# A change to a kernel

A Trainium2 kernel in raw Bass. Each change is traced through the code before it is run; then its result is given, and at the end why.

## The inputs

From the reference program:

~~~python
D_MODEL = 1024
BATCH = 1
SEQ = 512
DEPTH = 2
N_MIXERS = 2
N_NSA_LAYERS = (DEPTH + 1) // 2
N_HGRN_LAYERS = DEPTH // 2
NSA_HEADS = 16
NSA_KV_GROUPS = 4
NSA_GROUP_SIZE = NSA_HEADS // NSA_KV_GROUPS
NSA_HEAD_DIM = D_MODEL // NSA_HEADS
NSA_Q_DIM = NSA_HEADS * NSA_HEAD_DIM
NSA_KV_DIM = NSA_KV_GROUPS * NSA_HEAD_DIM
NSA_IN_DIM = NSA_Q_DIM + 6 * NSA_KV_DIM + 3 * NSA_HEADS
CMP_BLOCK = 32
CMP_STRIDE = 16
SEL_BLOCK = 64
N_SELECT = 8
WINDOW = 512
Q_BLOCK = 32
FORCED_SCORE = 1.0e4
REL_BUCKETS = 32
REL_MAX_DISTANCE = 1024
HGRN_EXPAND = 128
HGRN_HEADS = D_MODEL // HGRN_EXPAND
HGRN_KEY_DIM = HGRN_EXPAND
HGRN_VALUE_DIM = D_MODEL // HGRN_HEADS
HGRN_F_DIM = HGRN_HEADS * HGRN_KEY_DIM
HGRN_IN_DIM = 2 * HGRN_F_DIM + 2 * D_MODEL
HGRN_CHUNK = 32
MOE_GROUPS = 4
MOE_EXPERTS_PER_GROUP = 4
MOE_EXPERTS = MOE_GROUPS * MOE_EXPERTS_PER_GROUP
MOE_TOP_K = 2
MOE_FF = 512
MOE_ROW_BLOCK = 128
NORM_EPS = 1e-6
HEAD_DIM = 64
D_FF = 2752
A_HEADS = 6
A_WIDTH = 384
def setup_inputs(seed=0):
    out = dict(first_inputs(seed))
    for name, value in second_inputs(seed + 1).items():
        if name != "x":
            out[name + "_2"] = value
    return out
def setup_inputs(seed=0):
    import zlib
    import numpy as np
    out = dict(_drawn_inputs(seed))
    spreads = {}
    factors = {'norm_g': 3.33,
     'nsa_q_gain': 8.0,
     'nsa_k_gain': 8.0,
     'nsa_cmp_pe': 6.578,
     'hgrn_lower_bounds': 7.655,
     'hgrn_out_gain': 6.9,
     'ffn1_norm_2': 3.292,
     'rwkv_a0_2': 2.866,
     'rwkv_k_k_2': 8.0,
     'rwkv_k_a_2': 4.81,
     'rwkv_ln_w_2': 5.805,
     'rwkv_ln_b_2': 8.0,
     'rwkv_vres_mu_2': 44.427,
     'rwkv_v0_2': 67.989,
     'dsa_kv_norm_2': 8.0,
     'ffn2_norm_2': 4.671,
     'final_norm_2': 22.117}
    for name, (base, spread) in spreads.items():
        noise = np.random.default_rng([zlib.crc32(name.encode()), seed]).standard_normal(out[name].shape)
        drawn = base * np.exp(spread * noise) if base else spread * noise
        out[name] = jnp.asarray(drawn.astype(out[name].dtype))
    for name, factor in factors.items():
        out[name] = (out[name] * factor).astype(out[name].dtype)
    return out
~~~

## The kernel

This version passes the check below. Parts that the changes do not touch are left out, as marked.

~~~python
from contextlib import ExitStack
from itertools import chain
import numpy as np
import concourse.bass as bass
from concourse import mybir
ALU = mybir.AluOpType
ACT = mybir.ActivationFunctionType
F32 = mybir.dt.float32
F32R = mybir.dt.float32r
I32 = mybir.dt.int32
AX = mybir.AxisListType.X
NEG = -1.0e30
# ... lines 13 to 16 left out
ARENA = 26240
AEND = ARENA - 2048
NB = 23
NE = 16
# ... lines 21 to 51 left out
    def mark(self, *key):
        self.n += self.step
        if key:
            self.table[key] = self.n
        return self.sem, self.step
    def also(self, *key):
        self.table[key] = self.n
    def at(self, *key):
        return self.sem, self.table[key] if self.final else 0
# ... lines 61 to 63 left out
    def wait_ge(self, sem, value):
        if value > self.known.get(id(sem), 0):
            self.known[id(sem)] = value
            self.e.wait_ge(sem, value)
    def chain(self):
        self.wait_ge(self.sem, self.n)
# ... lines 70 to 83 left out
    def take(self, key, *ends):
        i = self.n % len(self.bufs)
        self.n += 1
        self.place[key], self.before_it[key], self.ends[i] = i, self.ends[i], ends
        return self.bufs[i]
    def buf(self, key):
        return self.bufs[self.place.get(key, 0)]
    def before(self, key):
        return [signal.at(*event) for signal, *event in self.before_it[key]]
# ... lines 93 to 97 left out
def by_pairs(x):
    return x.rearrange("p (b a) -> p a b", a=2)
def in_halves(x):
    return x.rearrange("p (a b) -> p a b", a=2)
# ... lines 102 to 114 left out
def build(nc, T, out):
    ctx = ExitStack()
    with ctx:
        def sb(name, shape, dt=F32):
            return ctx.enter_context(nc.sbuf_tensor(name, shape, dt))
        def sem(name):
            return ctx.enter_context(nc.semaphore(name))
        def both(name, n):
            with nc.sbuf_tensor(name, [128, n], F32) as a:
                pass
            return a, sb(name + "_r", [128, n], F32R)
        slot_bufs = [sb(f"slot{i}", [128, SLOT])[:, :] for i in range(NSLOT)]
        xT = sb("xT", [128, 8, 512])
# ... lines 128 to 130 left out
        small = sb("small", [128, NSMALL])
        const = sb("const", [128, NCONST])
        masks = sb("masks", [128, 7, 128], I32)
        modv = sb("modv", [128, 4, 24])
# ... lines 135 to 141 stand in the diff
        skew = nc.dram_tensor("skew", (16, 128 * 641), F32).ap()
        hrow = nc.dram_tensor("hrow", (512, 1024), F32).ap()
        yrow = [nc.dram_tensor(f"yrow{i}", (NG * 128, 1024), F32).ap() for i in range(2)]
        pe, act, dve, pool = (Engine(sem(f"{n}_done")) for n in ("pe", "act", "dve", "pool"))
        sp = Engine(sem("sp_none"))
# ... lines 147 to 165 left out
        slots = ring(list(zip(slot_bufs, weights_in)))
# ... lines 167 to 172 left out
            def take(self, key, *ends):
                return all_banks.take((self.stage, key), *ends)
            def buf(self, key):
                return all_banks.buf((self.stage, key))
            def before(self, key):
                return all_banks.before((self.stage, key))
# ... lines 179 to 201 left out
        def sm(name, a=0, b=None):
            o, w = SOFF[name]
            return small[:, o + a:o + (w if b is None else b)]
# ... lines 205 to 207 left out
        ident, ones, blk = cn("ident"), cn("ones"), cn("blk")
        eps, geps, ceps, qeps = tiny[:, 0:1], tiny[:, 1:2], tiny[:, 2:3], tiny[:, 3:4]
        cond, corners = tiny[:, 8:16], which[:, 0:1]
# ... lines 211 to 223 left out
        def tiles_job(src, kt=8, n=4):
            return (src, n * kt * 128, [(j * kt * 128 + k * 128, min(4, kt - k) * 128) for j in range(n)
                                        for k in range(0, kt, 4)])
        def halves_job(src, order=(1, 0)):
# ... lines 228 to 230 left out
        def fetch(s, key, src, cols, *ends):
            buf, arrived = slots.take(key, *ends)
            for end in slots.before(key):
                sp.wait_ge(*end)
            s.dma_start(buf[:, 0:cols], src).then_inc(*arrived.mark(*key))
# ... lines 236 to 246 left out
        def cut_hi(a, c, i):
# ... lines 248 to 251 left out
            src, arrived = slots.buf((c.name, "job", j))
            act.wait_ge(*arrived.at(c.name, "job", j))
# ... lines 254 to 256 left out
            a.activation(hi[:, 0:w], src[:, off:off + w], ACT.Copy).then_inc(*act.mark(c.name, "hi", i))
        def cut_lo(v, c, i):
# ... lines 259 to 262 left out
            src, _ = slots.buf((c.name, "job", j))
# ... lines 264 to 267 left out
        def lin3_pe(p, c, ps, pieces, name, count, rh, rl, end, kt=8, ready=None, first=0, stacked=False):
# ... lines 269 to 310 left out
        def tok3_pe(p, c, ps, pieces, name, width, rh, rl, end, ready=None):
# ... lines 312 to 344 left out
        def rms_act(a, name, ps, m, dst, bias=None, split=False):
# ... lines 346 to 360 left out
        def rms_dve(v, name, m, dst, gain, bias=None, lo=None):
# ... lines 362 to 364 left out
            def whole(k):
# ... lines 366 to 372 left out
                if lo is not None and bias is not None:
                    dve.chain()
                    v.tensor_scalar(b, b, bias[:, k:k + 1], None, ALU.add).then_inc(*dve.mark(name, "whole", k))
# ... lines 376 to 418 left out
        def norm_col_pe(p, m, ps):
# ... lines 420 to 427 left out
            t.then_inc(*pe.mark(n, "col"))
        def norm_col_act(a, m, ps):
            n = m.name
            act.wait_ge(*pe.at(n, "col"))
# ... lines 432 to 440 left out
        def norm_row_pe(p, m, ps):
# ... lines 442 to 446 left out
            p.matmul(bank, ones, m.diag.rearrange("p a b -> p (a b)"), start=True, stop=True, skip_group_check=True) \
                .then_inc(*pe.mark(n, "row"))
        def norm_row_act(a, m, ps):
            n = m.name
            act.wait_ge(*pe.at(n, "row"))
            a.activation(rs_row, ps.buf((n, "row")), ACT.Copy).then_inc(*act.mark(n, "row"))
        def group_pe(p, key, ps, mat, sq):
            bank = ps.take((*key, "ssq"), (act, *key, "root"))
            for e in ps.before((*key, "ssq")):
                pe.wait_ge(*e)
            pe.wait_ge(*act.at(*key, "sq"))
            p.matmul(bank[:, 0:sq.shape[-1]], mat, sq, start=True, stop=True, skip_group_check=True) \
                .then_inc(*pe.mark(*key, "ssq"))
        def group_act(a, key, ps, src, sq, rs, n):
            a.activation(sq, src, ACT.Square).then_inc(*act.mark(*key, "sq"))
# ... lines 462 to 464 left out
        def group_dve(v, key, dst, src, rs, gain):
# ... lines 466 to 468 left out
            if gain is None:
                v.tensor_tensor(dst, src, rs, ALU.mult).then_inc(*dve.mark(*key, "normed"))
            else:
                v.scalar_tensor_tensor(out=dst, in0=src, scalar=gain, in1=rs, op0=ALU.mult, op1=ALU.mult) \
                    .then_inc(*dve.mark(*key, "normed"))
        def factors_pe(p, bank, sq, count, at):
            for i in at:
                for t4 in range(4):
                    o = 2 * (t4 * count + i)
# ... lines 478 to 540 stand in the diff
        pre.slices = [(arena[:, 4096 + i * SLOT:4096 + (i + 1) * SLOT], weights_in[NSLOT + i]) for i in range(4)]
        ar = Arena(20480)
        pre.sq, pre.rs, pre.tmp = [ar.f(512), ar.f(512)], ar.f(512), [ar.f(512), ar.f(512)]
        arow = arena[:, ARENA - 1152:ARENA - 640]
        pre.rrow, pre.OH, pre.tbl = ar.f(640), ar.f(640), ar.f(16)
        pre.z = arena[:, 0:4096].rearrange("p (k t) -> p k t", k=8)
        pre.ps = Banks("pre")
        pre.cuts = None
        def pre_sp(s, cuts):
# ... lines 550 to 556 stand in the diff
            fetch_job(s, cuts, 1)
            for dst, src in ((small[:, EARLY:], T["small"][:, EARLY:]), (masks[:, :, :], T["masks"]),
                             (pre.OH[0:33, :], T["onehot"]), (pre.tbl[0:33, :], T["tbl"])):
                s.dma_start(dst, src).then_inc(*inputs_in.mark("all"))
# ... lines 561 to 572 left out
        def pre_row_pe(p):
            pe.wait_ge(*inputs_in.at("all"))
            for hf in range(2):
                bank = pre.ps.take(("row", hf), (dve, "pre", "row", hf))
                for e in pre.ps.before(("row", hf)):
                    pe.wait_ge(*e)
                p.matmul(bank[0:16, 0:320], pre.tbl[0:33, :], pre.OH[0:33, hf * 320:hf * 320 + 320], start=True,
                         stop=True, skip_group_check=True).then_inc(*pe.mark("pre", "row", hf))
        def pre_act(a, cuts):
            act.wait_ge(*consts_in.at("all"))
            act.wait_ge(*dve.at("pre", "consts"))
            a.activation(cond, sm("c"), ACT.Silu).then_inc(*act.mark("cond"))
            act.wait_ge(*x_in.at("all"))
            for k in range(8):
                if k > 1:
                    act.wait_ge(*pe.at("pre", "ssq", k - 2))
# ... lines 589 to 596 stand in the diff
            for k in range(8):
                act.wait_ge(*dve.at("pre", "z", k))
                a.activation(hTr[:, k, :], pre.z[:, k, :], ACT.Identity, scale=Acol[:, 0, k:k + 1], bias=modv[:, 0, k:k + 1]) \
                    .then_inc(*act.mark("pre", "h", k))
        def pre_dve(v, cuts, lo):
            v.memset(eps, 1e-6).then_inc(*dve.mark())
            v.memset(geps, 64e-5).then_inc(*dve.mark())
            v.memset(qeps, 64e-6).then_inc(*dve.mark())
# ... lines 605 to 611 stand in the diff
            dve.wait_ge(*act.at("pre", "root"))
            v.reciprocal(pre.rs, pre.rs).then_inc(*dve.mark())
# ... lines 614 to 621 stand in the diff
            def whole(k):
                if k > 1:
                    dve.wait_ge(*dve.at("pre", "lo", k - 2))
                v.tensor_scalar(pre.tmp[k % 2], pre.z[:, k, :], Acol[:, 0, k:k + 1], modv[:, 0, k:k + 1], ALU.mult, ALU.add) \
# ... lines 626 to 632 left out
        def pre_row_dve(v):
            for hf in range(2):
                dve.wait_ge(*pe.at("pre", "row", hf))
                v.tensor_copy(pre.rrow[0:16, hf * 320:hf * 320 + 320], pre.ps.buf(("row", hf))[0:16, 0:320]) \
                    .then_inc(*dve.mark("pre", "row", hf))
        nsa = Stage("nsa")
        ar = Arena()
        ar.at = 8192
        nsa.hl = Arena().r(8, 512)
        nsa.q = ar.f(8, 512)
        nsa.ks, nsa.kw = ar.f(2, 512), ar.f(2, 512)
        nsa.vt = ar.f(4, 512)
        nsa.gate = ar.f(4, 48)
        nsa.kcmp, nsa.vcmp = ar.f(2, 32), ar.f(2, 4, 64)
        nsa.hid = ar.f(4, 32)
        nsa.pev = ar.f(2)
        nsa.qr, nsa.qs, nsa.qneg = ar.f(8, 4, 2), ar.f(8, 4, 2), ar.f(8, 4, 2)
        mark = ar.at
        nsa.kcf, nsa.vcf = ar.f(1056), ar.f(1056)
        nsa.kc, nsa.vc = (x[:, 0:1024].rearrange("p (a b) -> p a b", a=2) for x in (nsa.kcf, nsa.vcf))
        nsa.raw = [[ar.f(512), ar.f(512)] for _ in range(2)]
        nsa.cmpw = ar.f(2, 32, 64)
        nsa.csq, nsa.crs = (nsa.kcf[:, i:i + 64].rearrange("p (a b) -> p a b", a=2) for i in (0, 64))
        nsa.cuts = Cuts("nsa", [tiles_job(T["nsa"][i]) for i in range(4)]
                        + [tiles_job(T["nsa"][5][:, 0:1024], n=1), rows_job(T["nsa"][4], 512)])
        nsa.ps = Banks("nsa")
        def bias_skew(s, side):
            sp.wait_ge(*bias_row_out.at("all"))
            s.dma_start(bass.AP(skew.tensor, 8 * side * 82048, [[82048, 8], [641, 128], [1, 640]]),
                        bass.AP(rdram.tensor, 8 * side * 640, [[640, 8], [0, 128], [1, 640]])).then_inc(*skewed[side].mark("all"))
        def bias_load(s, side):
            sp.wait_ge(*skewed[side].at("all"))
            s.dma_start(Rb[:, 8 - 8 * side:16 - 8 * side, :],
                        bass.AP(skew.tensor, 8 * side * 82048 + 127, [[640, 128], [82048, 8], [1, 512]])) \
                .then_inc(*bias_in[side].mark("all"))
        def nsa_norm(i):
            dst = (nsa.ks if i < 2 else nsa.kw)[:, i % 2, :] if i < 4 else nsa.q[:, i - 4, :]
            return dst, sm("k_gain", 1, 2) if i < 2 else sm("k_gain", 2, 3) if i < 4 else sm("q_gain")
        def nsa_proj_sp(s):
            fetch_job(s, nsa.cuts, 2)
            sp.wait_ge(*dve.at("pre", "row", 1))
            s.dma_start(rdram, pre.rrow[0:16, :]).then_inc(*bias_row_out.mark("all"))
# ... lines 675 to 677 left out
            sp.wait_ge(*dve.at("pre", "lo", 7))
            sp.wait_ge(*pe.at("ada col", 0, 0))
            s.dma_start(nsa.cmpw.rearrange("p a b c -> p (a b c)"), T["cmp1"]).then_inc(*cmp_in.mark("all"))
            for j in range(4, 6):
# ... lines 682 to 689 stand in the diff
                for e in nsa.ps.before(("q sums", i)):
# ... lines 691 to 708 stand in the diff
                    pe.wait_ge(*e)
                pe.wait_ge(*act.at("nsa", "hid", 1, 1))
                p.matmul(bank[:, 0:31], sm("w2k"), nsa.hid[:, aa, 0:31], start=True, stop=True, skip_group_check=True) \
                    .then_inc(*pe.mark("nsa", "kcmp", aa))
                bank = nsa.ps.take(("vcmp", aa), (dve, "nsa", "vcmp", aa))
                for e in nsa.ps.before(("vcmp", aa)):
                    pe.wait_ge(*e)
                for z in range(4):
                    half = z % 2
                    t = p.matmul(bank[32 * z:32 * z + 31, 0:64], nsa.hid[:, 2 + aa, 0:31], sm("w2v", half * 64, half * 64 + 64),
                                 start=True, stop=True, skip_group_check=True)
                t.then_inc(*pe.mark("nsa", "vcmp", aa))
            pieces = iter(range(len(nsa.cuts.pieces)))
            lin3_pe(p, nsa.cuts, nsa.ps, pieces, ("nsa", "raw"), 4, hTr, nsa.hl, lambda i: (act, "nsa", "raw", i),
                    ready=lambda k: dve.at("pre", "lo", k))
            pre_row_pe(p)
            for i in range(12):
                lin3_pe(p, nsa.cuts, nsa.ps, pieces, ("nsa", "proj", i), 1, hTr, nsa.hl,
                        lambda _: (act, "nsa", "norm", i, "sq"))
                if 0 < i < 5:
                    group_pe(p, ("nsa", "norm", i - 1), nsa.ps, blk, nsa.raw[(i - 1) % 2][0])
# ... lines 730 to 743 stand in the diff
            pe.wait_ge(*act.at("nsa", "sigmoid"))
            for t4 in range(4):
# ... lines 746 to 751 stand in the diff
            for i in range(4):
                cut_hi(a, c, 2 * i + 3)
                cut_hi(a, c, 2 * i + 4)
                act.wait_ge(*pe.at("nsa", "raw", i))
                a.activation(in_halves((nsa.kc if i < 2 else nsa.vc)[:, i % 2, :]), by_pairs(nsa.ps.buf(("nsa", "raw", i))),
                             ACT.Copy).then_inc(*act.mark("nsa", "raw", i))
            def squares(i):
                sq, bank = in_halves(nsa.raw[i % 2][0]), by_pairs(nsa.ps.buf(("nsa", "proj", i, 0)))
                act.wait_ge(*pe.at("nsa", "proj", i, 0))
                if i < 4:
                    a.activation(in_halves(nsa_norm(i)[0]), bank, ACT.Copy).then_inc(*act.mark())
                else:
                    a.activation(in_halves(nsa_norm(i)[0]), bank, ACT.Identity, scale=nsa_norm(i)[1]).then_inc(*act.mark())
# ... lines 765 to 767 left out
            def root(i):
                if i < 4:
# ... lines 770 to 773 left out
                    a.activation(rs, nsa.ps.buf(("nsa", "norm", i, "ssq")), ACT.Sqrt, scale=1.0 / 64, bias=eps) \
                        .then_inc(*act.mark("nsa", "norm", i, "root"))
                else:
                    act.wait_ge(*pe.at("nsa", "q sums", i))
                    a.activation(nsa.qr[:, i - 4].rearrange("p a b -> p (a b)"), nsa.ps.buf(("q sums", i))[:, 0:8], ACT.Sqrt,
                                 bias=qeps).then_inc(*act.mark("nsa", "q root", i))
            for i in range(12):
                cut_hi(a, c, 2 * i + 11)
                if i > 1:
# ... lines 783 to 794 stand in the diff
            cut_hi(a, c, 35)
            for aa in range(2):
                act.wait_ge(*pe.at("nsa", "kcmp", aa))
                a.activation(nsa.kcmp[:, aa, 0:31], nsa.ps.buf(("kcmp", aa))[:, 0:31], ACT.Copy) \
                    .then_inc(*act.mark("nsa", "kcmp", aa))
            for aa in range(2):
# ... lines 801 to 814 stand in the diff
                act.wait_ge(*pe.at("nsa", "v"))
                a.activation(nsa.vt[:, t4, :], nsa.ps.buf(("nsa", "v", t4)), ACT.Copy).then_inc(*act.mark("nsa", "v", t4))
        def nsa_proj_dve(v):
            c = nsa.cuts
            dve.wait_ge(*inputs_in.at("all"))
            for buf, of in ((nsa.kcf, "pe_k"), (nsa.vcf, "pe_v")):
                v.tensor_copy(buf[:, 1024:1056], sm(of)).then_inc(*dve.mark())
# ... lines 822 to 826 left out
            def norm(i):
                dst, gain = nsa_norm(i)
                group_dve(v, ("nsa", "norm", i), dst, dst, nsa.raw[i % 2][1], gain)
# ... lines 830 to 839 stand in the diff
            cut_lo(v, c, 35)
            for aa in range(2):
                dve.wait_ge(*pe.at("nsa", "vcmp", aa))
                dve.wait_ge(*dve.at("nsa", "vcmp zero"))
                for z in range(4):
                    zs = slice(32 * z, 32 * z + 31)
                    v.tensor_copy(nsa.vcmp[zs, aa, z, :], nsa.ps.buf(("vcmp", aa))[zs, 0:64]) \
                        .then_inc(*dve.mark("nsa", "vcmp", aa))
            cut_lo(v, c, 36)
# ... lines 849 to 862 stand in the diff
                dve.wait_ge(*pe.at("nsa", "v"))
                v.tensor_copy(nsa.vt[:, t4, :], nsa.ps.buf(("nsa", "v", t4))).then_inc(*dve.mark("nsa", "v", t4))
        ar.at = mark
        att = Stage("att")
        att.units = [(tile, qt) for tile in range(8) for qt in range(4)]
        att.raw, att.cmp = wbuf[:, 2048:2304], wbuf[:, 3840:4096]
        att.rows = [by_branch(x) for x in (wbuf[:, 2304:2816], wbuf[:, 2816:3840], ar.f(1536), ar.f(2048))]
        att.turned = [ar.f(1536), ar.f(2048)]
        att.st = [ar.f(24) for _ in range(4)]
        att.rooted = [wbuf[:, i * 1024:i * 1024 + 1024].rearrange("p (a b) -> p a b", a=2) for i in range(2)]
        att.ps = banks(0, 1, 2, 3, 4, 5)
        att.ada = banks(6)
        att.out = banks(7)
        att.lo = arena_r[:, 8192:12288].rearrange("p (k t) -> p k t", k=8)
# ... lines 877 to 881 left out
        def att_gates(tile, b):
            h = att_head(tile, 0)
            return nsa.gate[:, :, h * 3 + b:h * 3 + b + 13:12]
# ... lines 885 to 892 left out
        def att_turned(u):
# ... lines 894 to 899 stand in the diff
            def scores(u):
# ... lines 901 to 904 left out
                for b in (1, 2):
                    keys = nsa.ks if b == 1 else nsa.kw
                    for half, rows in enumerate(halves):
# ... lines 908 to 942 left out
            def values(u):
                tile, qt = att.units[u]
                if qt == 0:
                    att.out.take(tile, (dve, "att", "o lo", tile))
# ... lines 947 to 956 left out
                for b in (1, 2):
                    pe.wait_ge(*act.at("att", "turned", u, b if qt > 1 else 0, 1))
                    for k in range(qt + 1):
                        for half, rows in enumerate(halves):
# ... lines 961 to 965 left out
            n = len(att.units)
# ... lines 967 to 988 stand in the diff
                for half in range(2):
                    i = 2 * (b - 1) + half
                    act.wait_ge(*dve.at("att", "biased", u, b, half))
                    a.activation(pb[:, half], pb[:, half], ACT.Exp, scale=-1.0, bias=c[:, i:i + 1],
# ... lines 993 to 1018 left out
                    a.activation(hTr[:, tile, :], att.out.buf(tile), ACT.Copy).then_inc(*act.mark("att", "o hi", tile))
# ... lines 1020 to 1025 stand in the diff
                    exps(s, 1)
                if 0 <= t < n:
# ... lines 1028 to 1040 left out
                    cut_hi(a, cuts, 0)
                    cut_hi(a, cuts, 1)
# ... lines 1043 to 1056 stand in the diff
                pb, c = att.rows[qt][:, b - 1], att.st[qt]
                w = (qt + 1) * 128
# ... lines 1059 to 1069 left out
            def cmp_bias(u):
                tile = att.units[u][0]
                c = att.st[0]
                dve.wait_ge(*bias_in[tile // 4].at("all"))
# ... lines 1074 to 1096 left out
            def scale(u):
# ... lines 1098 to 1109 left out
                for b in (1, 2):
                    gates = att_gates(tile, b)[:, qt, :]
# ... lines 1112 to 1125 left out
                    dve.wait_ge(*act.at("att", "o hi", tile))
                    v.tensor_tensor(att.lo[:, tile, :], att.out.buf(tile), hTr[:, tile, :].bitcast(F32), ALU.subtract) \
                        .then_inc(*dve.mark("att", "o lo", tile))
            n = len(att.units)
# ... lines 1130 to 1135 stand in the diff
                    bias(s, 2)
                    if att.units[s][1] == 0:
# ... lines 1138 to 1140 left out
                if s == n:
                    cut_lo(v, cuts, 0)
# ... lines 1143 to 1153 stand in the diff
                pool.wait_ge(*bias_in[tile // 4].at("all"))
                pool.wait_ge(*act.at("nsa", "q root", tile + 4))
# ... lines 1156 to 1191 left out
        def res_dve(v, m, gate, moe):
            edge(dve, m.name)
            route_early_dve(v, moe)
            for i in range(8):
# ... lines 1196 to 1201 left out
                v.scalar_tensor_tensor(out=in_halves(xT[:, i, :]), in0=by_pairs(m.ps.buf((m.name, "out", i))),
                                       scalar=gate[:, i:i + 1],
                                       in1=in_halves(xT[:, i, :]), op0=ALU.mult, op1=ALU.add).then_inc(*dve.mark(m.name, "out", i))
# ... lines 1205 to 1270 left out
        def moe_sp(s, m):
            n = m.name
            def rows(*t4s):
                for t4 in t4s:
                    sp.wait_ge(*m.row_end(t4, 1))
                    s.dma_start(hrow[t4 * 128:t4 * 128 + 128, :], m.rows[:, t4, :]).then_inc(*tokens_out.mark(n, "all"))
            expert = {}
            def load(b, i):
                dst, arrived = m.w.take((b, i), (act, n, "hi", b, i, 3), (dve, n, "lo", b, i, 3))
                for e in m.w.before((b, i)):
                    sp.wait_ge(*e)
                which = bass.ds(expert[b] + NE * m.l, 1) if b in expert else slice(NE * m.l + b, NE * m.l + b + 1)
                src = T["moe"][which, i, :, :].rearrange("a p c -> (a p) c")
                s.dma_start(dst, src).then_inc(*arrived.mark(n, "w", b, i))
            def up(b):
                if b == NE:
                    sp.wait_ge(*dve.at(n, "experts"))
# ... lines 1288 to 1293 left out
            for i, ends in enumerate(slots.ends):
                for signal, *event in ends:
                    sp.wait_ge(*signal.at(*event))
                load(0, i)
            for eng in (pe, act, dve):
                sp.wait_ge(*eng.at(n, "cuts used"))
# ... lines 1300 to 1302 left out
            sp.wait_ge(*pe.at(n, "row", 3, 1))
            load(1, 1)
            sp.wait_ge(*pe.at(n, "x turned", 0, 1))
            sp.wait_ge(*tokens_out.at(n, "all"))
            sp.wait_ge(*gathered[1].at(n, 1))
# ... lines 1308 to 1312 left out
            for part in range(2):
                sp.wait_ge(*act.at(n, "hi", NB - 1, part, 3))
                sp.wait_ge(*dve.at(n, "lo", NB - 1, part, 3))
        def moe_hi(a, m, piece):
            n, (b, part, j) = m.name, piece
            src, arrived = m.w.buf((b, part))
# ... lines 1319 to 1323 left out
        def moe_lo(v, m, piece):
            n, (b, part, j) = m.name, piece
            src, _ = m.w.buf((b, part))
# ... lines 1327 to 1357 left out
        def moe_pe(p, m):
# ... lines 1359 to 1409 left out
            def index():
                bank = m.rps.take("index", (dve, n, "index"))
                for e in m.rps.before("index"):
                    pe.wait_ge(*e)
                pe.wait_ge(*dve.at(n, "one hot"))
                for i in range(8):
                    t = p.matmul(bank[:, 0:NB + 1], m.Lt[:, i, :], m.Rt[:, i, :], start=i == 0, stop=i == 7,
                                 skip_group_check=True)
                t.then_inc(*pe.mark(n, "index"))
# ... lines 1419 to 1933 left out
        hg.raw = Arena(2560).f(1024)
        ar = Arena(4 * 4096)
        hg.R0, hg.rows = ar.f(2, 8, 128), ar.f(2, 8, 128)
# ... lines 1937 to 1939 left out
        hg.after, hg.diag1 = hg.places[:, 0:128], hg.places[:, 288:320]
# ... lines 1941 to 1951 left out
        hg.ps = Banks("hgrn")
# ... lines 1953 to 1957 left out
        hg.cuts.next = hg.out
# ... lines 1959 to 2055 left out
        def hg_proj_act(a):
# ... lines 2057 to 2062 left out
            for k in range(8):
                act.wait_ge(*dve.at("hgrn", "whole", k))
                a.activation(hTr[:, k, :], hg_tmp(k), ACT.Identity,
                             bias=modv[:, 2, k:k + 1]).then_inc(*act.mark("hgrn", "x hi", k))
# ... lines 2067 to 2488 left out
                v.tensor_copy(hg.ss[:, 4 * h:4 * h + 4], hg.misc.buf(("sums", h))[:, 0:4]).then_inc(*dve.mark("hgrn", "sums", h))
# ... lines 2490 to 2681 left out
                    v.tensor_tensor(in_halves(sg), by_pairs(bank), in_halves(rs_row), ALU.mult).then_inc(*dve.mark(n, "gate", part, f))
# ... lines 2683 to 2718 left out
        def mix_plan(l):
# ... lines 2720 to 2763 left out
            early, late = slot_bufs[1], slot_bufs[0]
# ... lines 2765 to 2885 left out
        def mix_proj_act(a, m):
            n, c = m.name, m.cuts
            side = index_act(a, m)
            for s in range(len(m.order) + 2):
                first, second = mix_cuts(m, s)
# ... lines 2891 to 2939 left out
        def mix_proj_dve(v, m):
            n, c = m.name, m.cuts
            side = index_dve(v, m)
            def scaled(i):
                if i is None:
                    for t4 in range(4):
                        dve.wait_ge(*act.at(n, "tok", t4))
                        col = rs_col[:, t4:t4 + 1]
# ... lines 2948 to 2952 left out
                dst, bank, row = in_halves(m.dsts[i]), by_pairs(m.ps.buf((n, "proj", i))), in_halves(rs_row)
# ... lines 2954 to 2971 left out
            for s in range(len(m.order) + 3):
                first, second = mix_cuts(m, s)
# ... lines 2974 to 3003 left out
        def ret_pe(p, m):
            n = m.name
            for z in range(4):
# ... lines 3007 to 3009 left out
                src = m.rq[:, z, :] if z < 2 else m.rk[:, z - 2, :]
# ... lines 3011 to 3351 left out
            def take(key, *end):
                bank = ps.take(key, *end)
                for e in ps.before(key):
                    pe.wait_ge(*e)
                return bank
# ... lines 3357 to 3405 left out
        def rwkv_in_act(a, m):
# ... lines 3407 to 3414 left out
            for i in range(3):
                for j, dst in ((1, m.a), (0, m.lw), (2, m.g)):
# ... lines 3417 to 3420 left out
                    else:
                        a.activation(dst[:, i, :], bank, ACT.Sigmoid,
                                     bias=sm(("w0", "a0")[j], 3 * l + i, 3 * l + i + 1)).then_inc(*act.mark(n, "lora", i, j))
# ... lines 3424 to 3436 left out
            for i in range(3):
                a.activation(m.kt[i], m.a[:, i, :], ACT.Identity, scale=sm("ka", 3 * l + i, 3 * l + i + 1),
                             bias=m.omk[:, i:i + 1]).then_inc(*act.mark(n, "kt", i))
# ... lines 3440 to 3531 left out
            def take(what, end):
                bank = [m.cps.take((what, i, r), end(r)) for r in range(2)]
                for r in range(2):
                    for e in m.cps.before((what, i, r)):
                        pe.wait_ge(*e)
                return bank
# ... lines 3538 to 3661 left out
            def take(key, *end):
                bank = ps.take(key, *end)
                for e in ps.before(key):
                    pe.wait_ge(*e)
                return bank
# ... lines 3667 to 3920 left out
        def mix_out_sp(s, m, c):
            for j, name in enumerate((" chunks", " rwkv norm")):
                for eng in (pe, act, dve):
                    sp.wait_ge(*eng.at("edge", m.name + name))
# ... lines 3925 to 3928 left out
        fin.ps = Banks("fin")
# ... lines 3930 to 3935 left out
        def fin_dve(v):
            norm_col_dve(v, fin.norm)
            dve.wait_ge(*act.at("fin norm", "row"))
# ... lines 3939 to 3941 left out
        def fin_sp(s):
            for k in range(8):
                sp.wait_ge(*dve.at("fin", k))
                s.dma_start(out[:, k, :], fin.o[:, k, :]).then_inc(*result_out.mark("all"))
            sp.wait_ge(*result_out.at("all"))
# ... lines 3947 to 3954 left out
        for l in range(2):
            ffns[l][0].cuts.next = mixes[l].cuts
            mixes[l].out.next, mixes[l].after = ffns[l][1].cuts, ffns[l][1].norm
        ffns[0][1].cuts.next = ffns[1][0].cuts
# ... lines 3959 to 3966 stand in the diff
            moe_sp(s, moes[1])
            for l in range(2):
                fetch_job(s, ffns[l][0].cuts, 0)
                if l == 0:
                    sp.wait_ge(*combined[7].at("moe1"))
# ... lines 3972 to 4138 left out
def lay_out(a):
# ... lines 4140 to 4151 left out
    out["nsa"] = np.concatenate([_tiles(w[:, cols], 4),
                                 _halved(_rows(np.concatenate([w[:, 1792:2048], w[:, 2304:2560]], axis=1))),
                                 _tiles(_pad(w[:, 2560:2608], 512), 4)], axis=0)
    cw = a["nsa_cmp_w1"][0].reshape(2, 32, 64, 64)
    out["cmp1"] = np.tile(cw.transpose(2, 0, 1, 3).reshape(64, 4096), (2, 1))
# ... lines 4157 to 4179 left out
    for l in range(2):
# ... lines 4181 to 4183 left out
        extra = a["rwkv_vres_w_in_2"][0] if l else np.zeros((1024, 16), f)
# ... lines 4185 to 4224 left out
def kernel(**inputs):
# ... lines 4226 to 4230 left out
    T = {k[3:]: nc.dram_tensor(k, v.shape, mybir.dt.from_np(v.dtype), kind="ExternalInput").ap()
# ... lines 4232 to 4237 left out
~~~

## The check

Each version is built for the chip and then run in the instruction-level simulator with its race detector on. The run must end, and the outputs must be finite and agree with the reference within bounds. A version can fail by a data race, a semaphore race, a deadlock, NaN or inf, wrong values, a read of memory that it has not written, or a refusal by the build. The simulator fills memory that was never written with NaN and refuses most reads of bytes that still belong to an earlier tile.

## Change 1, to the kernel above

~~~diff
--- before.py
+++ after.py
@@ -135,7 +135,7 @@
         Acol = sb("Acol", [128, 4, 8])
         tiny = sb("tiny", [128, 64])
         condz = sb("condz", [128, 8, 63])[:, :, :]
-        which = sb("which", [128, 32])[:, 0:6]
+        which = sb("which", [128, 32])[:, 0:20]
         arena, arena_r = both("arena", ARENA)
         psum = [ctx.enter_context(nc.psum_tensor(f"ps{i}", [128, 512], F32)) for i in range(8)]
         rdram = nc.dram_tensor("rdram", (16, 640), F32).ap()
@@ -478,63 +478,47 @@
                     t = p.matmul(bank[:, o:o + 2], sq(i)[:, t4 * 128:t4 * 128 + 128], blk[:, 0:128:64], start=True, stop=True,
                                  skip_group_check=True)
             return t
-        adas = [[(0, sl) for sl in range(4)], [(0, 4), (0, 5)]] + [[(j, sl) for sl in range(6)] for j in range(1, 4)]
-        early, late = adas[0:1], adas[1:]
-        def ada_pe(p, ps, groups):
-            for group in groups:
-                n, (j, at) = len(group), group[0]
-                bank = ps.take(("ada", j, at), (act, "ada row", j, at))
-                for e in ps.before(("ada", j, at)):
-                    pe.wait_ge(*e)
-                for s, (j, sl) in enumerate(group):
-                    src, arrived = slots.buf(("ada", j, sl)) if group in late else pre.slices[sl]
-                    w = src.rearrange("p (k c) -> p k c", k=8)
-                    pe.wait_ge(*arrived.at("ada", j, sl))
-                    pe.wait_ge(*dve.at("cond"))
-                    for k in range(8):
-                        c = k % 4 * 32
-                        t = p.matmul(bank[c:c + 32, :], condz[:, k, 31 - s:63 - s], w[:, k, :], start=k < 4 and s == 0,
-                                     stop=k > 3 and s == n - 1, skip_group_check=True)
-                    t.then_inc(*pe.mark("ada", j, sl))
-                    yield
-                    yield
-                    if s < n - 1:
-                        yield
-                bank = ps.take(("ada col", j, at), (dve, "ada", j, at))
-                for e in ps.before(("ada col", j, at)):
-                    pe.wait_ge(*e)
-                pe.wait_ge(*act.at("ada row", j, at))
-                for m in range(4):
-                    t = p.matmul(bank[:, m:m + 4 * n - 3:4], arow[:, m * 128:m * 128 + 128], which[:, 0:n], start=True,
-                                 stop=True, skip_group_check=True)
-                t.then_inc(*pe.mark("ada col", j, at))
+        early, late = [(0, sl) for sl in range(4)], [(0, 4), (0, 5)] + [(j, sl) for j in range(1, 4) for sl in range(6)]
+        def ada_pe(p, ps, group):
+            n, first = len(group), group[0]
+            bank = ps.take(("ada", *first), (act, "ada row", *first))
+            for e in ps.before(("ada", *first)):
+                pe.wait_ge(*e)
+            for s, (j, sl) in enumerate(group):
+                src, arrived = slots.buf(("ada", j, sl)) if group is late else pre.slices[sl]
+                w = src.rearrange("p (k c) -> p k c", k=8)
+                pe.wait_ge(*arrived.at("ada", j, sl))
+                pe.wait_ge(*dve.at("cond"))
+                for k in range(8):
+                    c = k % 4 * 32
+                    t = p.matmul(bank[c:c + 32, :], condz[:, k, 31 - s:63 - s], w[:, k, :], start=k < 4 and s == 0,
+                                 stop=k > 3 and s == n - 1, skip_group_check=True)
+                t.then_inc(*pe.mark("ada", j, sl))
                 yield
-        def ada_act(a, ps, groups):
-            for group in groups:
-                i, (j, at) = adas.index(group), group[0]
-                for _ in range(3 * len(group) - 2):
-                    yield
-                act.wait_ge(*pe.at("ada", *group[-1]))
-                if i:
-                    act.wait_ge(*pe.at("ada col", *adas[i - 1][0]))
-                a.activation(arow, ps.buf(("ada", j, at)), ACT.Copy).then_inc(*act.mark("ada row", j, at))
-                yield
-                yield
-        def ada_dve(v, ps, groups):
-            for group in groups:
-                n, (j, at) = len(group), group[0]
-                for _ in range(3 * n - 1):
-                    yield
-                dve.wait_ge(*pe.at("ada col", j, at))
-                v.tensor_tensor(modv[:, j, at * 4:at * 4 + 4 * n], ps.buf(("ada col", j, at))[:, 0:4 * n],
-                                sm("ada_b", j * 24 + at * 4, j * 24 + at * 4 + 4 * n), ALU.add) \
-                    .then_inc(*dve.mark("ada", j, at))
-                if (j, 3) in group:
-                    dve.chain()
-                    v.scalar_tensor_tensor(out=Acol[:, j, :], in0=modv[:, j, 8:16], scalar=1.0,
-                                           in1=sm("norm_g", 8 * j, 8 * j + 8), op0=ALU.add, op1=ALU.mult) \
-                        .then_inc(*dve.mark("ada all", j))
-                yield
+            bank = ps.take(("ada col", *first), (dve, "ada", *first))
+            for e in ps.before(("ada col", *first)):
+                pe.wait_ge(*e)
+            pe.wait_ge(*act.at("ada row", *first))
+            for m in range(4):
+                t = p.matmul(bank[:, m:m + 4 * n - 3:4], arow[:, m * 128:m * 128 + 128], which[:, 0:n], start=True,
+                             stop=True, skip_group_check=True)
+            t.then_inc(*pe.mark("ada col", *first))
+        def ada_act(a, ps, group):
+            first = group[0]
+            act.wait_ge(*pe.at("ada", *group[-1]))
+            if group is late:
+                act.wait_ge(*pe.at("ada col", *early[0]))
+            a.activation(arow, ps.buf(("ada", *first)), ACT.Copy).then_inc(*act.mark("ada row", *first))
+        def ada_dve(v, ps, group):
+            first, n = group[0], 4 * len(group)
+            at = first[0] * 24 + first[1] * 4
+            dve.wait_ge(*pe.at("ada col", *first))
+            v.tensor_tensor(modv.rearrange("p a b -> p (a b)")[:, at:at + n], ps.buf(("ada col", *first))[:, 0:n],
+                            sm("ada_b", at, at + n), ALU.add).then_inc(*dve.mark("ada", *first))
+            dve.chain()
+            for j in (range(1, 4) if group is late else range(1)):
+                v.scalar_tensor_tensor(out=Acol[:, j, :], in0=modv[:, j, 8:16], scalar=1.0, in1=sm("norm_g", 8 * j, 8 * j + 8),
+                                       op0=ALU.add, op1=ALU.mult).then_inc(*dve.mark("ada all", j))
         pre = Stage("pre")
         ar = Arena()
         Rb = ar.f(16, 512)
@@ -550,7 +534,7 @@
             s.dma_start(small[:, 0:EARLY], T["small"][:, 0:EARLY]).then_inc(*consts_in.mark("all"))
             s.dma_start(const[:, :], T["const"]).then_inc(*consts_in.mark("all"))
             s.dma_start(xT[:, :, :], T["x"]).then_inc(*x_in.mark("all"))
-            for j, sl in chain(*early):
+            for j, sl in early:
                 dst, arrived = pre.slices[sl]
                 s.dma_start(dst, T["ada"][j * 6 + sl]).then_inc(*arrived.mark("ada", j, sl))
             fetch_job(s, cuts, 0)
@@ -589,8 +573,7 @@
                 a.activation(pre.sq[k % 2], xT[:, k, :], ACT.Square).then_inc(*act.mark("pre", "sq", k))
             act.wait_ge(*pe.at("pre", "ssq", 7))
             a.activation(pre.rs, pre.ps.buf("ssq"), ACT.Sqrt, scale=1.0 / 1024, bias=eps).then_inc(*act.mark("pre", "root"))
-            for _ in ada_act(a, pre.ps, early):
-                pass
+            ada_act(a, pre.ps, early)
             for i in range(3):
                 cut_hi(a, cuts, i)
             act.wait_ge(*dve.at("ada all", 0))
@@ -605,7 +588,7 @@
             v.memset(ceps, -1.0e20).then_inc(*dve.mark("pre", "consts"))
             v.memset(condz, 0.0).then_inc(*dve.mark())
             dve.wait_ge(*consts_in.at("all"))
-            v.tensor_reduce(which, ident.rearrange("p (a s) -> p s a", a=4)[:, 0:6, :], AX, ALU.add).then_inc(*dve.mark())
+            v.tensor_reduce(which, ident.rearrange("p (a s) -> p s a", a=4)[:, 0:20, :], AX, ALU.add).then_inc(*dve.mark())
             dve.chain()
             dve.wait_ge(*act.at("cond"))
             v.tensor_copy(condz[:, :, 31], cond).then_inc(*dve.mark("cond"))
@@ -614,8 +597,7 @@
             dve.chain()
             for k in range(8):
                 v.tensor_tensor(pre.z[:, k, :], xT[:, k, :], pre.rs, ALU.mult).then_inc(*dve.mark("pre", "z", k))
-            for _ in ada_dve(v, pre.ps, early):
-                pass
+            ada_dve(v, pre.ps, early)
             for i in range(3):
                 cut_lo(v, cuts, i)
             dve.chain()
@@ -682,8 +664,6 @@
                 fetch_job(s, nsa.cuts, j)
             sp.wait_ge(*pe.at("nsa", "raw", 0))
             bias_load(s, 0)
-            sp.wait_ge(*pe.at("nsa", "v"))
-            bias_load(s, 1)
         def nsa_proj_pe(p):
             def q_sums(i):
                 bank = nsa.ps.take(("q sums", i), (act, "nsa", "q root", i))
@@ -691,18 +671,19 @@
                     pe.wait_ge(*e)
                 pe.wait_ge(*act.at("nsa", "norm", i, "sq"))
                 factors_pe(p, bank, lambda _: nsa.raw[i % 2][0], 1, (0,)).then_inc(*pe.mark("nsa", "q sums", i))
-            def compress(side):
-                buf = (nsa.kcf, nsa.vcf)[side]
-                bank = nsa.ps.take(("cmp1", side), (act, "nsa", "hid", side, 1))
-                for e in nsa.ps.before(("cmp1", side)):
-                    pe.wait_ge(*e)
+            def compress():
+                for half in range(2):
+                    nsa.ps.take(("cmp1", half), (act, "nsa", "hid", 1, 1))
+                    for e in nsa.ps.before(("cmp1", half)):
+                        pe.wait_ge(*e)
                 pe.wait_ge(*cmp_in.at("all"))
                 pe.wait_ge(*act.at("nsa", "raw", 3))
-                for j in range(32):
-                    for rows in (slice(0, 64), slice(64, 128)):
-                        t = p.matmul(bank[rows, 0:65], nsa.cmpw[rows, side, j, :], buf[rows, j:j + 1025:16], start=j == 0,
-                                     stop=j == 31, skip_group_check=True)
-                t.then_inc(*pe.mark("nsa", "cmp1", side))
+                for side, buf in enumerate((nsa.kcf, nsa.vcf)):
+                    for j in range(32):
+                        for half, rows in enumerate((slice(0, 64), slice(64, 128))):
+                            t = p.matmul(nsa.ps.buf(("cmp1", half))[rows, side * 128:side * 128 + 65], nsa.cmpw[rows, side, j, :],
+                                         buf[rows, j:j + 1025:16], start=j == 0, stop=j == 31, skip_group_check=True)
+                t.then_inc(*pe.mark("nsa", "cmp1"))
             def compressed(aa):
                 bank = nsa.ps.take(("kcmp", aa), (act, "nsa", "kcmp", aa))
                 for e in nsa.ps.before(("kcmp", aa)):
@@ -730,14 +711,11 @@
                 elif i:
                     q_sums(i - 1)
                 if i == 9:
-                    for side in range(2):
-                        compress(side)
+                    compress()
             for aa in range(2):
                 compressed(aa)
             q_sums(11)
             lin3_pe(p, nsa.cuts, nsa.ps, pieces, ("nsa", "gates"), 1, hTr, nsa.hl, lambda _: (act, "nsa", "sigmoid"))
-            for aa in range(2):
-                group_pe(p, ("nsa", "cnorm", aa), nsa.ps, blk, nsa.csq[:, aa, 0:31])
             bank = nsa.ps.take("gates", (dve, "nsa", "gates"))
             for e in nsa.ps.before("gates"):
                 pe.wait_ge(*e)
@@ -746,6 +724,8 @@
                 t = p.transpose(bank[:, t4 * 48:t4 * 48 + 48], nsa.raw[0][0][0:48, t4 * 128:t4 * 128 + 128],
                                 ident[0:48, 0:48])
             t.then_inc(*pe.mark("nsa", "gates turned"))
+            for aa in range(2):
+                group_pe(p, ("nsa", "cnorm", aa), nsa.ps, blk, nsa.csq[:, aa, 0:31])
             tok3_pe(p, nsa.cuts, nsa.ps, pieces, ("nsa", "v"), 512, hTr, nsa.hl, lambda t4: (act if t4 > 1 else dve, "nsa", "v", t4))
         def nsa_proj_act(a):
             c = nsa.cuts
@@ -783,12 +763,13 @@
                     root(i - 2)
                 cut_hi(a, c, 2 * i + 12)
                 if i == 10:
-                    for side in range(2):
-                        act.wait_ge(*dve.at("nsa", "pev", side))
-                        for aa in range(2):
-                            a.activation(nsa.hid[:, side * 2 + aa, 0:31],
-                                         nsa.ps.buf(("cmp1", side))[:, aa * 32:aa * 32 + 31], ACT.Silu,
-                                         bias=nsa.pev[:, side:side + 1]).then_inc(*act.mark("nsa", "hid", side, aa))
+                    for half, rows in enumerate((slice(0, 64), slice(64, 128))):
+                        act.wait_ge(*dve.at("nsa", "pev", half))
+                        for side in range(2):
+                            bank = nsa.ps.buf(("cmp1", half))[rows, side * 128:side * 128 + 64]
+                            a.activation(nsa.hid[rows, side * 2:side * 2 + 2, 0:31],
+                                         bank.rearrange("p (a b) -> p a b", a=2)[:, :, 0:31], ACT.Silu,
+                                         bias=nsa.pev[rows, side:side + 1]).then_inc(*act.mark("nsa", "hid", side, half))
                 squares(i)
             root(10)
             root(11)
@@ -801,14 +782,14 @@
                 act.wait_ge(*act.at("nsa", "kcmp", aa))
                 a.activation(nsa.csq[:, aa, 0:31], nsa.kcmp[:, aa, 0:31], ACT.Square).then_inc(*act.mark("nsa", "cnorm", aa, "sq"))
             cut_hi(a, c, 36)
+            act.wait_ge(*pe.at("nsa", "gates", 0))
+            act.wait_ge(*pe.at("nsa", "q sums", 10))
+            a.activation(in_halves(nsa.raw[0][0][0:48, :]), by_pairs(nsa.ps.buf(("nsa", "gates", 0))[0:48, :]),
+                         ACT.Sigmoid).then_inc(*act.mark("nsa", "sigmoid"))
             for aa in range(2):
                 act.wait_ge(*pe.at("nsa", "cnorm", aa, "ssq"))
                 a.activation(nsa.crs[:, aa, 0:31], nsa.ps.buf(("nsa", "cnorm", aa, "ssq"))[:, 0:31], ACT.Sqrt, scale=1.0 / 64,
                              bias=eps).then_inc(*act.mark("nsa", "cnorm", aa, "root"))
-            act.wait_ge(*pe.at("nsa", "gates", 0))
-            act.wait_ge(*pe.at("nsa", "q sums", 10))
-            a.activation(in_halves(nsa.raw[0][0][0:48, :]), by_pairs(nsa.ps.buf(("nsa", "gates", 0))[0:48, :]),
-                         ACT.Sigmoid).then_inc(*act.mark("nsa", "sigmoid"))
             for i in range(8):
                 cut_hi(a, c, 37 + i)
             for t4 in range(2, 4):
@@ -830,10 +811,10 @@
             for i in range(12):
                 cut_lo(v, c, 2 * i + 11)
                 if i == 10:
-                    for side in range(2):
-                        dve.wait_ge(*pe.at("nsa", "cmp1", side))
-                        v.tensor_copy(nsa.pev[:, side:side + 1], nsa.ps.buf(("cmp1", side))[:, 64:65]) \
-                            .then_inc(*dve.mark("nsa", "pev", side))
+                    dve.wait_ge(*pe.at("nsa", "cmp1"))
+                    for half, rows in enumerate((slice(0, 64), slice(64, 128))):
+                        v.tensor_copy(nsa.pev[rows, :], nsa.ps.buf(("cmp1", half))[rows, 64:193:128]) \
+                            .then_inc(*dve.mark("nsa", "pev", half))
                 cut_lo(v, c, 2 * i + 12)
                 if 1 < i < 6:
                     norm(i - 2)
@@ -849,14 +830,14 @@
             dve.wait_ge(*act.at("nsa", "q root", 11))
             x, y, z = (x.rearrange("p a b c -> p (a b c)") for x in (nsa.qr, nsa.qs, nsa.qneg))
             v.reciprocal(y, x).then_inc(*dve.mark("nsa", "q scale"))
+            dve.wait_ge(*pe.at("nsa", "gates turned"))
+            v.tensor_copy(nsa.gate, nsa.ps.buf("gates")[:, 0:192].rearrange("p (a b) -> p a b", a=4)) \
+                .then_inc(*dve.mark("nsa", "gates"))
             for aa in range(2):
                 kc0 = nsa.kcmp[:, aa, 0:31]
                 group_dve(v, ("nsa", "cnorm", aa), kc0, kc0, nsa.crs[:, aa, 0:31], sm("k_gain", 0, 1))
             dve.wait_ge(*dve.at("nsa", "q scale"))
             v.tensor_scalar(z, y, -1.0, None, ALU.mult).then_inc(*dve.mark("nsa", "q factor"))
-            dve.wait_ge(*pe.at("nsa", "gates turned"))
-            v.tensor_copy(nsa.gate, nsa.ps.buf("gates")[:, 0:192].rearrange("p (a b) -> p a b", a=4)) \
-                .then_inc(*dve.mark("nsa", "gates"))
             for i in range(8):
                 cut_lo(v, c, 37 + i)
             for t4 in range(2):
@@ -894,6 +875,7 @@
             qt = att.units[u][1]
             n = 4 * (qt + 1) * 128
             return by_branch(att.turned[qt % 2][:, 0:n] if qt else att.turned[0][:, 256:256 + n])
+        att.slices = [1 + 2 * i + i // 2 for i in range(10)]
         def att_pe(p):
             edge(pe, "att")
             extra = ada_pe(p, att.ada, late)
@@ -967,22 +949,16 @@
             for s in range(n + 3):
                 if s < n:
                     scores(s)
-                if s == 1:
-                    next(extra)
-                elif s == 2:
-                    for _ in range(3):
-                        next(extra)
                 if 0 <= s - 2 < n:
                     turn(s - 2)
+                if s in att.slices or s == n - 3:
+                    next(extra, None)
+                    if s < n - 3:
+                        next(extra)
                 if 0 <= s - 3:
-                    next(extra, None)
-                    next(extra, None)
                     values(s - 3)
-            for _ in extra:
-                pass
         def att_act(a, cuts):
             edge(act, "att")
-            extra = ada_act(a, att.ada, late)
             def exps(u, b):
                 qt = att.units[u][1]
                 pb, c = att.rows[qt][:, b - 1], att.st[qt]
@@ -1020,6 +996,8 @@
             n = len(att.units)
             for s in range(n + 4):
                 t = s - 2
+                if s == n - 4:
+                    ada_act(a, att.ada, late)
                 if 0 <= s - 4:
                     output(s - 4)
                 if s < n:
@@ -1043,14 +1021,8 @@
                 elif s == n + 1:
                     act.wait_ge(*dve.at("att", "biased", n - 2, 2, 1))
                     cut_hi(a, cuts, 2)
-                if 0 <= s - 3 < n:
-                    for _ in range(2 if s > 3 else 6):
-                        next(extra, None)
-            for _ in extra:
-                pass
         def att_dve(v, cuts):
             edge(dve, "att")
-            extra = ada_dve(v, att.ada, late)
             v.memset(att.raw, NEG).then_inc(*dve.mark("att", "masked"))
             def bias(u, b):
                 tile, qt = att.units[u]
@@ -1130,6 +1102,8 @@
             for s in range(n + 4):
                 if s < n:
                     bias(s, 1)
+                if s == n - 2:
+                    ada_dve(v, att.ada, late)
                 if 0 <= s - 4:
                     output(s - 4)
                 if s < n:
@@ -1143,11 +1117,6 @@
                     cut_lo(v, cuts, 1)
                 elif s == n + 1:
                     cut_lo(v, cuts, 2)
-                if 0 <= s - 3 < n:
-                    for _ in range(2 if s > 3 else 6):
-                        next(extra, None)
-            for _ in extra:
-                pass
         def att_pool(g):
             edge(pool, "att")
             for u, (tile, qt) in enumerate(att.units):
@@ -3959,8 +3928,11 @@
         def sync_program(s):
             pre_sp(s, nsa.cuts)
             nsa_proj_sp(s)
-            for j, sl in chain(*late):
+            for i, (j, sl) in enumerate(late):
                 fetch(s, ("ada", j, sl), T["ada"][j * 6 + sl], SLOT, (pe, "ada", j, sl))
+                if i == 1:
+                    sp.wait_ge(*pe.at("nsa", "v"))
+                    bias_load(s, 1)
             fetch_jobs(s, nsa_res.cuts)
             moe_sp(s, moes[0])
             hg_sp(s)
~~~

### Trace

1. Hunks in order.
- `which` widens from 6 to 20 columns of a [128, 32] tile.
- `ada_pe/act/dve`: `late` becomes one group of 2 + 18 = 20 slices in one bank; only `ada_pe` stays a generator, with one yield per slice.
- `pre_sp`, `pre_act`, `pre_dve`: new call forms; the reduce fills 20 columns.
- `nsa_proj_sp`: the wait on ("nsa","v") and `bias_load(s, 1)` leave.
- `compress`: banks go by partition half, sides by column; one mark ("nsa","cmp1").
- PE, ACT, DVE: gates transpose, sigmoid and gate copy move ahead of the cnorm work.
- ACT Silu and DVE pev copy go by half.
- `att.slices` sets the steps at which `att_pe` advances `extra`.
- `ada_act` runs at s == n-4, `ada_dve` at s == n-2.
- `sync_program`: `bias_load(s, 1)` follows late fetch 1.

2. Ada row matmuls. `condz[:, k, 31 - s:63 - s]` for s = 0..19 starts at 31..12, inside 63 columns, and puts `cond` on output partition c+s < c+32. `start=k < 4 and s == 0` opens each quadrant once. The Trainium skill (PSUM — Partial Sum Buffer) states that a first matmul clears bits per bank and quadrant only, so the four quadrants are independent. Each adds k and k+4 over 20 slices onto separate rows. `which[p, s]` is 1 where p % 32 == s, written before the "cond" mark that PE waits for.

3. Column matmuls. `bank[:, m:m + 77:4]` has 20 elements, highest column 79. Each `start=True` clears bits, not data, and nothing accumulates. Column 4s+m maps to flat `modv` index at+4s+m. For late, at = 16, n = 80, range 16..96 = 4 × 24. Slice (1,0) has s = 2, index 24, which is modv[:,1,0]. For early, at = 0, n = 16. Both align with `ada_b`.

4. Generator count. `att.slices` = 1, 3, 6, 8, 11, 13, 16, 18, 21, 23. n = 32, n-3 = 29. Ten steps of two calls give 20 calls for 20 yields. The call at s = 29 runs the column part and ends under `next(extra, None)`. No bare `next` meets the end.

5. Bank reuse in `att.ada` (bank 6). The column take waits for (act,"ada row",0,4). ACT at its step 28 waits for PE ("ada",3,5), marked at PE step 23, and copies into `arow`. PE's work up to step 23 needs only ACT steps below 28. PE's step 29 waits on ACT step 28, already reachable. DVE at step 30 waits for "ada col" from PE step 29, after `scores(29)` and `turn(27)`, which rest on DVE steps up to 29. No cycle forms. The earlier read of `arow` is covered by the wait on ("ada col",0,0).

6. `ada_dve` neighbours. `dve.chain()` separates the `modv` write from the three `Acol` ops. `modv[:,0,16:24]` is now written at DVE step 30; `res_dve` reads its gate after `edge(dve, ...)`, whose body is left out. The old code also wrote the last groups late in the stage.

7. SP order. Fetches 0 and 1 take slots freed by nsa cut ends. Then SP waits for PE ("nsa","v"), which needs no DMA that SP issues later, and issues `bias_load(s, 1)` before fetch 2. `bias_in[1]` is first needed at tile 4, unit 16. Fetch 2 onward waits only on PE ada marks or nsa ends, and PE consumes slices in fetch order. The DMA keeps its wait on ("nsa","v"), so its destination `Rb[:, 0:8, :]` is guarded as before.

8. Compress accumulation. Bank h receives only rows 64h..64h+63, columns 0:65 for side 0 and 128:193 for side 1. Side 0 finishes all 32 j before side 1's `start` clears the bits, and its data stays. Different row tiles now write different banks. Two banks are taken, as before.

9. Compress readers: can ACT and DVE meet in one bank? DVE copies `[rows, 64:193:128]`, columns 64 and 192, into `pev[rows, 0:2]`, bank 0 then bank 1. ACT waits for ("pev",0), then reads bank 0 while DVE reads bank 1. It waits for ("pev",1) before bank 1. That wait also carries PE's "cmp1" mark and covers the bias read. Marks come in order hid(0,0), (1,0), (0,1), (1,1), so the end ("hid",1,1) is last and serves both the bank release and `compressed`. Columns aa·32+n match the old layout, giving `hid[rows, 2·side+aa]`. All 128 rows are written.

10. Moved sigmoid, data side. It writes `nsa.raw[0][0][0:48]`, last read by `q_sums(10)`, and keeps that wait. Its earlier writer `squares(10)` is ordered through the same PE mark. The transposes wait for "sigmoid". The cnorm `group_pe` waits for its own "sq" mark, issued earlier on ACT. The roots wait for "ssq", which PE now issues after the transposes; the transposes need only the sigmoid, which ACT issues before the roots. The DVE gate copy waits for "gates turned" before the cnorm ops. This chain has no cycle.

11. Moved sigmoid, ring side. Take order at the tail: kcmp0, vcmp0, kcmp1, vcmp1, qsums11, gates proj, "gates", cnorm0, cnorm1, v0..v3. With eight banks, gates proj, "gates" and cnorm0 reuse banks from trips 10 and 11 (compress at i = 9 precedes proj10, qsums9, proj11, qsums10). Counting back eight: gates proj follows qsums9, "gates" follows proj11, cnorm0 follows qsums10, cnorm1 follows kcmp0. Their ends are ACT marks issued before `cut_hi(a, c, 36)`. v0..v2 follow vcmp0, kcmp1, vcmp1, and v3 follows qsums11, all early. The ring size is in lines left out. The next stage's takes are on its own rings (`att.ps`, `att.ada`, `att.out`) and come after `edge(pe, "att")`, whatever the order here.

12. Table sets: Square, Sigmoid, Sqrt in the new order change only the loads placed by the build.

13. Removed waits. The old `act.wait_ge(*pe.at("ada col", previous group))` has no purpose with one late group. The old final drain `for _ in extra` in `att_pe` is replaced by the counts of step 4; those in `att_act` and `att_dve` go with their generators. DVE's "q factor" op keeps its wait on "q scale". One open point is `arow = arena[:, 25088:25600]`, now written at ACT step 28 and read at PE step 29. The att arena buffers from `mark` (8192+4096+2048+2048+192+64+512+128+2+192 = 17474) add 1536+2048+1536+2048+96 = 7264, ending near 24738, below 25088. ACT's `cut_hi` for the next stage comes at s ≥ n; its buffers are left out.

14. Weighing. Indices, accumulation groups, generator count and wait chains all close on printed lines. The riskiest new access is the shared-bank read of step 9, closed by `act.wait_ge(*dve.at("nsa", "pev", half))`. Next is the late `modv`/`Acol` write, closed for DVE by `dve.chain()` and for other engines by stage edges that are left out. The forecast is a pass.

Verdict before the run: it passes the check (chance of passing: 77 in 100).

### Result

The version passed the check.

## Why change 1 passed

A near version failed with a data race:

~~~text
PsumBankConflict: PSUM bank conflict (core 0): Activation READ(ps2) and the earlier DVE READ(ps2) both use PSUM bank 2, partitions 0-31, and nothing orders them: the earlier instruction is DVE instruction #82 and engine Activation is only synchronized with DVE instructions through #81.
Prior Instruction I-29589 : DVE TensorCopy out=[dt.float32@arena_set+17281:[[26240, 64], [1, 1]]] in=[dt.float32@ps2_set+192:[[512, 64], [1, 1]]]  update:S[dve_done]++1
[cut]
~~~

From that version to this one:

~~~diff
--- before.py
+++ after.py
@@ -764,11 +764,11 @@
                 cut_hi(a, c, 2 * i + 12)
                 if i == 10:
-                    for side in range(2):
-                        act.wait_ge(*dve.at("nsa", "pev", side))
-                        for half, rows in enumerate((slice(0, 64), slice(64, 128))):
-                            at = side * 128
+                    for half, rows in enumerate((slice(0, 64), slice(64, 128))):
+                        act.wait_ge(*dve.at("nsa", "pev", half))
+                        for side in range(2):
+                            bank = nsa.ps.buf(("cmp1", half))[rows, side * 128:side * 128 + 64]
                             a.activation(nsa.hid[rows, side * 2:side * 2 + 2, 0:31],
-                                         nsa.ps.buf(("cmp1", half))[rows, at:at + 64].rearrange("p (a b) -> p a b", a=2)[:, :, 0:31],
-                                         ACT.Silu, bias=nsa.pev[rows, side:side + 1]).then_inc(*act.mark("nsa", "hid", side, half))
+                                         bank.rearrange("p (a b) -> p a b", a=2)[:, :, 0:31], ACT.Silu,
+                                         bias=nsa.pev[rows, side:side + 1]).then_inc(*act.mark("nsa", "hid", side, half))
                 squares(i)
             root(10)
@@ -812,10 +812,8 @@
                 cut_lo(v, c, 2 * i + 11)
                 if i == 10:
-                    for side in range(2):
-                        dve.wait_ge(*pe.at("nsa", "cmp1"))
-                        for half, rows in enumerate((slice(0, 64), slice(64, 128))):
-                            at = side * 128 + 64
-                            v.tensor_copy(nsa.pev[rows, side:side + 1], nsa.ps.buf(("cmp1", half))[rows, at:at + 1]) \
-                                .then_inc(*dve.mark("nsa", "pev", side))
+                    dve.wait_ge(*pe.at("nsa", "cmp1"))
+                    for half, rows in enumerate((slice(0, 64), slice(64, 128))):
+                        v.tensor_copy(nsa.pev[rows, :], nsa.ps.buf(("cmp1", half))[rows, 64:193:128]) \
+                            .then_inc(*dve.mark("nsa", "pev", half))
                 cut_lo(v, c, 2 * i + 12)
                 if 1 < i < 6:
~~~

The exposed place is the pair of `("cmp1", half)` banks. After the change each holds both sides (columns 0:65 and 128:193), and both DVE and ACT read it. The Trainium skill (PSUM — Partial Sum Buffer) states the rule: two engines in one bank and 32-partition quadrant at once collide, reads against reads and disjoint columns included. The message agrees with it.

Here DVE reads each bank once, `[rows, 64:193:128]`, and marks `("nsa", "pev", half)`. ACT waits with `act.wait_ge(*dve.at("nsa", "pev", half))` before touching that bank, so no DVE read of it remains.

The near version looped by `side`. ACT waited for `("nsa", "pev", 0)`, met after DVE's second copy, then read half 0's bank; nothing ordered that read after DVE's third copy (side 1, half 0), which reads the same bank. The message names that copy: `ps2_set+192` is `side * 128 + 64` for side 1 on 64 partitions from 0, and `arena_set+17281` is column 1 of `nsa.pev`, which starts at 17280. It is #82, and ACT was synchronized only through #81. The ACT instruction is cut from the message; it is likely the first Silu, side 0, half 0.

In the original kernel banks went by side, so a wait by side followed the bank's only DVE read.

The trace in hindsight. Step 9 decided it, and step 14 named the right access and wait. Step 13 is false where it lists the "ada col" wait as removed and says it "has no purpose with one late group": it stays as `act.wait_ge(*pe.at("ada col", *early[0]))`, guarding the overwrite of `arow`, as step 5 noted. The counts hold: 20 calls, column 79, range 16..96, 17474 + 7264 = 24738.

Steps 5, 6, 7 and 11 rested partly on left-out lines (attention waits, `edge`, slot count, ring size), as did step 13's "s ≥ n". Step 14 is therefore false where it says that the wait chains "all close on printed lines". The pass settles those doubts for the simulator only; the chip was not run.

To carry over. When a change regroups which data shares a PSUM bank, list every engine's reads per bank and quadrant, and check that the second engine's wait follows the first engine's last read of that bank, not only the read that yields the value it needs.
